# Residual-stream tiles moved from fixed SBUF storage to shared slots with a DRAM copy, plus a paced operand prefetch

A Trainium2 kernel in Tile, reviewed for correctness before it was run.

## The reference

~~~python
import jax, jax.numpy as jnp
from jax import lax
import numpy as np
D_MODEL = 1024
BATCH = 1
SEQ = 512
DEPTH = 2
CHUNK = 64
PLE_DIM = 256
D_FF = 2816
CONV_W = 4
RET_HEADS = 4
RET_DK = 64
RET_DV = 64
RET_W = RET_HEADS * RET_DV
LRU_W = 384
LRU_BLOCKS = 6
LRU_BLOCK = LRU_W // LRU_BLOCKS
LRU_C = 8.0
GDN_HEADS = 6
GDN_DK = 64
GDN_DV = 64
GDN_W = GDN_HEADS * GDN_DV
D_MIX = RET_W + LRU_W + GDN_W
IN_WIDTHS = (RET_W, RET_W, RET_W, RET_W, LRU_W, LRU_W, GDN_W, GDN_W, GDN_W, GDN_W, GDN_HEADS, GDN_HEADS)
D_IN = sum(IN_WIDTHS)
ROPE_THETA = 10000.0
ALPHA = (2 * DEPTH) ** 0.25
BETA_INIT = (8 * DEPTH) ** -0.25
LN_EPS = 1e-5
kernel_name = 'hybrid_retention_rglru_gdn_macaron_deepnorm'
def layer_norm(x, g, b):
    xf = x.astype(jnp.float32)
    mu = jnp.mean(xf, -1, keepdims=True)
    var = jnp.mean(jnp.square(xf - mu), -1, keepdims=True)
    return ((xf - mu) * lax.rsqrt(var + LN_EPS) * g + b).astype(x.dtype)
def head_norm(t, eps=1e-5):
    mu = jnp.mean(t, -1, keepdims=True)
    return (t - mu) * lax.rsqrt(jnp.var(t, -1, keepdims=True) + eps)
def rms_norm(t, g, eps=1e-6):
    return t * lax.rsqrt(jnp.mean(t * t, -1, keepdims=True) + eps) * g
def l2_normalize(t, eps=1e-6):
    return t * lax.rsqrt(jnp.sum(t * t, -1, keepdims=True) + eps)
def swiglu(x, w_gate, w_up, w_down):
    return (jax.nn.silu(x @ w_gate) * (x @ w_up)) @ w_down
def causal_depthwise_conv(x, w, b=None):
    K = w.shape[0]
    S = x.shape[1]
    xp = jnp.pad(x, ((0, 0), (K - 1, 0), (0, 0)))
    y = sum(w[k] * xp[:, k:k + S] for k in range(K))
    return y if b is None else y + b
def rotary(t, positions):
    half = t.shape[-1] // 2
    inv_freq = ROPE_THETA ** (-jnp.arange(half, dtype=jnp.float32) / half)
    ang = positions.astype(jnp.float32)[..., None] * inv_freq
    cos = jnp.cos(ang)[:, :, None, :]
    sin = jnp.sin(ang)[:, :, None, :]
    t1, t2 = t[..., :half], t[..., half:]
    return jnp.concatenate([t1 * cos - t2 * sin, t2 * cos + t1 * sin], -1)
def retention_chunked(q, k, v, positions):
    B, S, H, _ = q.shape
    N = S // CHUNK
    q = rotary(q, positions) * RET_DK ** -0.5
    k = rotary(k, positions)
    log_gamma = jnp.log1p(-jnp.exp2(-5.0 - jnp.arange(H, dtype=jnp.float32)))
    idx = jnp.arange(CHUNK, dtype=jnp.float32)
    intra = jnp.exp(jnp.abs(idx[:, None] - idx[None, :])[None] * log_gamma[:, None, None])
    cross = jnp.exp((idx + 1.0)[None] * log_gamma[:, None])
    tail = jnp.exp((CHUNK - 1.0 - idx)[None] * log_gamma[:, None])
    chunk_decay = jnp.exp(CHUNK * log_gamma)
    qc = q.reshape(B, N, CHUNK, H, RET_DK)
    kc = k.reshape(B, N, CHUNK, H, RET_DK)
    vc = v.reshape(B, N, CHUNK, H, RET_DV)
    scores = jnp.einsum('bnihd,bnjhd->bnhij', qc, kc) * intra
    o_intra = jnp.einsum('bnhij,bnjhe->bnihe', scores, vc)
    kv = jnp.einsum('bnjhd,hj,bnjhe->nbhde', kc, tail, vc)
    def step(state, kv_n):
        return state * chunk_decay[None, :, None, None] + kv_n, state
    _, states = lax.scan(step, jnp.zeros((B, H, RET_DK, RET_DV), jnp.float32), kv)
    o_cross = jnp.einsum('bnihd,hi,nbhde->bnihe', qc, cross, states)
    return (o_intra + o_cross).reshape(B, S, H, RET_DV)
def rg_lru(x, conv_w, conv_b, w_a, b_a, w_x, b_x, lam):
    B, S, _ = x.shape
    x = causal_depthwise_conv(x, conv_w, conv_b)
    xb = x.reshape(B, S, LRU_BLOCKS, LRU_BLOCK)
    r = jax.nn.sigmoid(jnp.einsum('bsgi,gij->bsgj', xb, w_a).reshape(B, S, LRU_W) + b_a)
    i = jax.nn.sigmoid(jnp.einsum('bsgi,gij->bsgj', xb, w_x).reshape(B, S, LRU_W) + b_x)
    log_a = LRU_C * r * jax.nn.log_sigmoid(lam)
    a = jnp.exp(log_a)
    b = jnp.sqrt(-jnp.expm1(2.0 * log_a)) * (i * x)
    def combine(left, right):
        a1, b1 = left
        a2, b2 = right
        return a1 * a2, a2 * b1 + b2
    _, h = lax.associative_scan(combine, (a, b), axis=1)
    return h
def gated_delta_chunked(q, k, v, g, beta):
    B, S, H, DK = q.shape
    DV = v.shape[-1]
    N = S // CHUNK
    def to_chunks(t):
        return jnp.moveaxis(t.reshape(B, N, CHUNK, H, *t.shape[3:]), 3, 2)
    q = to_chunks(q) * DK ** -0.5
    k = to_chunks(k)
    v = to_chunks(v)
    g = to_chunks(g)
    beta = to_chunks(beta)
    gc = jnp.cumsum(g, axis=-1)
    incl = jnp.tril(jnp.ones((CHUNK, CHUNK), bool))
    strict = jnp.tril(jnp.ones((CHUNK, CHUNK), bool), -1)
    decay = jnp.where(incl, jnp.exp(jnp.minimum(gc[..., :, None] - gc[..., None, :], 0.0)), 0.0)
    kk = jnp.einsum('bnhid,bnhjd->bnhij', k, k)
    a_mat = jnp.where(strict, beta[..., :, None] * kk * decay, 0.0) + jnp.eye(CHUNK, dtype=jnp.float32)
    rhs = jnp.concatenate([v * beta[..., None], k * (beta * jnp.exp(gc))[..., None]], -1)
    sol = lax.linalg.triangular_solve(a_mat, rhs, left_side=True, lower=True, unit_diagonal=True)
    u, w = sol[..., :DV], sol[..., DV:]
    qk = jnp.einsum('bnhid,bnhjd->bnhij', q, k) * decay
    q_dec = q * jnp.exp(gc)[..., None]
    g_last = gc[..., -1]
    k_tail = k * jnp.exp(g_last[..., None] - gc)[..., None]
    xs = (jnp.moveaxis(u, 1, 0), jnp.moveaxis(w, 1, 0), jnp.moveaxis(qk, 1, 0),
          jnp.moveaxis(q_dec, 1, 0), jnp.moveaxis(k_tail, 1, 0), jnp.moveaxis(g_last, 1, 0))
    def step(state, inp):
        u_n, w_n, qk_n, qd_n, kt_n, gl_n = inp
        v_new = u_n - jnp.einsum('bhcd,bhde->bhce', w_n, state)
        o = jnp.einsum('bhcd,bhde->bhce', qd_n, state) + jnp.einsum('bhij,bhje->bhie', qk_n, v_new)
        state = state * jnp.exp(gl_n)[..., None, None] + jnp.einsum('bhcd,bhce->bhde', kt_n, v_new)
        return state, o
    _, o = lax.scan(step, jnp.zeros((B, H, DK, DV), jnp.float32), xs)
    return jnp.transpose(o, (1, 0, 3, 2, 4)).reshape(B, S, H, DV)
def hybrid_mixer(x, positions, w_in, ret_norm_g, lru_conv_w, lru_conv_b, lru_w_a, lru_b_a,
                 lru_w_x, lru_b_x, lru_lambda, gdn_conv_w, gdn_a_log, gdn_dt_bias, gdn_norm_g, w_out):
    B, S, _ = x.shape
    h = (x @ w_in).astype(jnp.float32)
    splits = np.cumsum(IN_WIDTHS)[:-1].tolist()
    q_r, k_r, v_r, g_r, x_l, gate_l, q_g, k_g, v_g, z_g, a_g, b_g = jnp.split(h, splits, axis=-1)
    o_r = retention_chunked(q_r.reshape(B, S, RET_HEADS, RET_DK), k_r.reshape(B, S, RET_HEADS, RET_DK),
                            v_r.reshape(B, S, RET_HEADS, RET_DV), positions)
    o_r = head_norm(o_r).reshape(B, S, RET_W) * ret_norm_g * jax.nn.silu(g_r)
    o_l = rg_lru(x_l, lru_conv_w, lru_conv_b, lru_w_a, lru_b_a, lru_w_x, lru_b_x, lru_lambda) * jax.nn.gelu(gate_l)
    qkv = jax.nn.silu(causal_depthwise_conv(jnp.concatenate([q_g, k_g, v_g], -1), gdn_conv_w))
    q_g, k_g, v_g = jnp.split(qkv, 3, axis=-1)
    q_g = l2_normalize(q_g.reshape(B, S, GDN_HEADS, GDN_DK))
    k_g = l2_normalize(k_g.reshape(B, S, GDN_HEADS, GDN_DK))
    v_g = v_g.reshape(B, S, GDN_HEADS, GDN_DV)
    beta = jax.nn.sigmoid(b_g)
    g = -jnp.exp(gdn_a_log) * jax.nn.softplus(a_g + gdn_dt_bias)
    o_g = gated_delta_chunked(q_g, k_g, v_g, g, beta)
    o_g = (rms_norm(o_g, gdn_norm_g) * jax.nn.silu(z_g.reshape(B, S, GDN_HEADS, GDN_DV))).reshape(B, S, GDN_W)
    o = jnp.concatenate([o_r, o_l, o_g], -1).astype(x.dtype)
    return o @ w_out
def setup_inputs(seed: int = 0) -> dict:
    key = jax.random.key(seed)
    counter = [0]
    def nk():
        counter[0] += 1
        return jax.random.fold_in(key, counter[0])
    f32 = jnp.float32
    L = DEPTH
    def nrm(shape, fan_in, scale=1.0):
        return jax.random.normal(nk(), shape, f32) * (scale * fan_in ** -0.5)
    def gain(shape):
        return 1.0 + 0.02 * jax.random.normal(nk(), shape, f32)
    def bias(shape):
        return 0.02 * jax.random.normal(nk(), shape, f32)
    x = jax.random.normal(nk(), (BATCH, SEQ, D_MODEL), f32)
    p = jax.random.normal(nk(), (DEPTH, BATCH, SEQ, PLE_DIM), f32)
    start = jax.random.randint(nk(), (BATCH, 1), 0, 4096, jnp.int32)
    positions = start + jnp.arange(SEQ, dtype=jnp.int32)[None, :]
    a0 = jax.random.uniform(nk(), (L, LRU_W), f32, 0.9, 0.999)
    lru_lambda = jnp.log(a0) - jnp.log1p(-a0)
    gdn_a_log = jnp.log(jax.random.uniform(nk(), (L, GDN_HEADS), f32, 1.0, 16.0))
    dt = jnp.exp(jax.random.uniform(nk(), (L, GDN_HEADS), f32, np.log(1e-3), np.log(1e-1)))
    gdn_dt_bias = dt + jnp.log(-jnp.expm1(-dt))
    return {
        'x': x,
        'p': p,
        'positions': positions,
        'ln_ffn1_g': gain((L, D_MODEL)),
        'ln_ffn1_b': bias((L, D_MODEL)),
        'ffn1_w_gate': nrm((L, D_MODEL, D_FF), D_MODEL),
        'ffn1_w_up': nrm((L, D_MODEL, D_FF), D_MODEL),
        'ffn1_w_down': nrm((L, D_FF, D_MODEL), D_FF, BETA_INIT),
        'w_in': nrm((L, D_MODEL, D_IN), D_MODEL),
        'ret_norm_g': gain((L, RET_W)),
        'lru_conv_w': nrm((L, CONV_W, LRU_W), CONV_W),
        'lru_conv_b': bias((L, LRU_W)),
        'lru_w_a': nrm((L, LRU_BLOCKS, LRU_BLOCK, LRU_BLOCK), LRU_BLOCK),
        'lru_b_a': bias((L, LRU_W)),
        'lru_w_x': nrm((L, LRU_BLOCKS, LRU_BLOCK, LRU_BLOCK), LRU_BLOCK),
        'lru_b_x': bias((L, LRU_W)),
        'lru_lambda': lru_lambda,
        'gdn_conv_w': nrm((L, CONV_W, 3 * GDN_W), CONV_W),
        'gdn_a_log': gdn_a_log,
        'gdn_dt_bias': gdn_dt_bias,
        'gdn_norm_g': gain((L, GDN_DV)),
        'w_out': nrm((L, D_MIX, D_MODEL), D_MIX, BETA_INIT),
        'ln_mix_g': gain((L, D_MODEL)),
        'ln_mix_b': bias((L, D_MODEL)),
        'ffn2_w_gate': nrm((L, D_MODEL, D_FF), D_MODEL),
        'ffn2_w_up': nrm((L, D_MODEL, D_FF), D_MODEL),
        'ffn2_w_down': nrm((L, D_FF, D_MODEL), D_FF, BETA_INIT),
        'ple_w_gate': nrm((L, D_MODEL, D_MODEL), D_MODEL),
        'ple_w_proj': nrm((L, PLE_DIM, D_MODEL), PLE_DIM, BETA_INIT),
        'ln_ffn2_g': gain((L, D_MODEL)),
        'ln_ffn2_b': bias((L, D_MODEL)),
    }
def reference(x, p, positions, ln_ffn1_g, ln_ffn1_b, ffn1_w_gate, ffn1_w_up, ffn1_w_down,
              w_in, ret_norm_g, lru_conv_w, lru_conv_b, lru_w_a, lru_b_a, lru_w_x, lru_b_x, lru_lambda,
              gdn_conv_w, gdn_a_log, gdn_dt_bias, gdn_norm_g, w_out, ln_mix_g, ln_mix_b,
              ffn2_w_gate, ffn2_w_up, ffn2_w_down, ple_w_gate, ple_w_proj, ln_ffn2_g, ln_ffn2_b):
    for i in range(DEPTH):
        x = layer_norm(ALPHA * x + 0.5 * swiglu(x, ffn1_w_gate[i], ffn1_w_up[i], ffn1_w_down[i]),
                       ln_ffn1_g[i], ln_ffn1_b[i])
        mix = hybrid_mixer(x, positions, w_in[i], ret_norm_g[i], lru_conv_w[i], lru_conv_b[i],
                           lru_w_a[i], lru_b_a[i], lru_w_x[i], lru_b_x[i], lru_lambda[i],
                           gdn_conv_w[i], gdn_a_log[i], gdn_dt_bias[i], gdn_norm_g[i], w_out[i])
        x = layer_norm(ALPHA * x + mix, ln_mix_g[i], ln_mix_b[i])
        ffn = 0.5 * swiglu(x, ffn2_w_gate[i], ffn2_w_up[i], ffn2_w_down[i])
        ple = jax.nn.sigmoid(x @ ple_w_gate[i]) * (p[i] @ ple_w_proj[i])
        x = layer_norm(ALPHA * x + ffn + ple, ln_ffn2_g[i], ln_ffn2_b[i])
    return x
_drawn_inputs = setup_inputs
def setup_inputs(seed=0):
    import zlib
    import numpy as np
    out = dict(_drawn_inputs(seed))
    spreads = {}
    factors = {'ret_norm_g': 22.092,
     'lru_conv_b': 6.548,
     'lru_b_a': 188.47,
     'lru_b_x': 57.665,
     'gdn_norm_g': 27.418,
     'lru_w_a': 2.75}
    for name, (base, spread) in spreads.items():
        noise = np.random.default_rng([zlib.crc32(name.encode()), seed]).standard_normal(out[name].shape)
        drawn = base * np.exp(spread * noise) if base else spread * noise
        out[name] = __import__('jax').numpy.asarray(drawn.astype(out[name].dtype))
    for name, factor in factors.items():
        out[name] = (out[name] * factor).astype(out[name].dtype)
    return out
~~~

## The kernel before

This version passed the check below.

Parts that the change does not touch are left out, as marked.

~~~python
import math
from collections import deque
from contextlib import ExitStack
import concourse.bass as bass
import concourse.tile as tile
from concourse import mybir
from concourse._compat import with_exitstack
F32 = mybir.dt.float32
F32R = mybir.dt.float32r
F16 = mybir.dt.float16
I32 = mybir.dt.int32
AF = mybir.ActivationFunctionType
ALU = mybir.AluOpType
AX = mybir.AxisListType
S, D, L, FF = 512, 1024, 2, 2816
MT = FF // 128
ALPHA = (2 * L) ** 0.25
LN_EPS = 1e-5
LAG = 7
GROUP = 2
NSLOT = 40
NRAW = 4
TARGET = 14.0
LEVELS = (2, 4, 8, 16, 32, 64)
HOP = 110.0
BACKLOG = 1800.0
GUARD = 6
ROOM_D = 4
ROOM_1, ROOM_2, ROOM_3, ROOM_O, ROOM_R = 5, 4, 3, 2, 5
INORDER = True
PAIRS = (1, 2, 3, 0)
ORDER = "qxlrzg"
C_ID, C_U, C_V, C_STR, C_ONE, C_LV = 0, 128, 256, 384, 512, 640
C_PR = C_LV + 128 * 7
C_RT = C_PR + 128
N_RT = 4 * 128 + 2 * 128 + 4
C_FR = C_RT + N_RT
NC_ = C_FR + 1
V_GC, V_LC, V_LB, V_BA, V_BX, V_LAM, V_RN, V_GN, V_AL, V_DT, NV = 0, 36, 48, 51, 54, 57, 60, 62, 63, 69, 75
class Slots:
    def __init__(self, pool, n, pre):
        self.pool, self.pre = pool, pre
        self.free = deque(range(n))
        self.at = {}
        self.count = 0
    def get(self, shape, dtype):
        assert self.free, f"no {self.pre} slot left"
        i = self.free.popleft()
        self.count += 1
        t = self.pool.tile(shape, dtype, tag=f"{self.pre}{i}", name=f"{self.pre}{i}_{self.count}")
        self.at[id(t)] = (i, t)
        return t
    def put(self, *tiles):
        for t in tiles:
            self.free.append(self.at.pop(id(t))[0])
class Halves:
    def __init__(self, slots):
        self.slots = slots
        self.open = {}
        self.at = {}
    def get(self, dtype, cols=512, kind=F32):
        lst = self.open.setdefault(kind, [])
        if lst:
            t, j = lst.pop()
        else:
            t = self.slots.get([128, 2, 512], kind)
            t_id = id(t)
            self.at[t_id] = [t, 2]
            lst.append((t, 1))
            j = 0
        ap = t[:, j, :]
        if dtype != kind:
            ap = ap.bitcast(dtype)
        return Half(self, t, j, ap[:, 0:cols], kind)
    def put(self, h):
        lst = self.open.setdefault(h.kind, [])
        lst.append((h.tile, h.j))
        if sum(1 for t, _ in lst if t is h.tile) == 2:
            self.open[h.kind] = [e for e in lst if e[0] is not h.tile]
            self.slots.put(h.tile)
class Half:
    def __init__(self, owner, t, j, ap, kind):
        self.owner, self.tile, self.j, self.ap, self.kind = owner, t, j, ap, kind
    def put(self):
        self.owner.put(self)
@with_exitstack
def tile_trunk(ctx: ExitStack, tc: tile.TileContext, a, out):
    nc = tc.nc
    PSUM = bass.MemoryType.PSUM
    cpool = ctx.enter_context(tc.tile_pool(name="const", bufs=1))
    rpool = ctx.enter_context(tc.tile_pool(name="raw", bufs=NRAW))
    spool = ctx.enter_context(tc.tile_pool(name="slots", bufs=1))
    small = ctx.enter_context(tc.tile_pool(name="small", bufs=2))
    ppool = ctx.enter_context(tc.tile_pool(name="psum", bufs=1, space=PSUM))
    slots = Slots(spool, NSLOT, "s")
    ps = Slots(ppool, 8, "p")
    halves = Halves(slots)
    def bank(dtype=F32):
        return ps.get([128, 512] if dtype == F32 else [128, 1024], dtype)
    class Ctx:
        def __init__(self, t=0.0, e=None, gen=None):
            self.t, self.t0, self.gen, self.done = t, t, gen, False
    clk = dict(P=0.0, D=0.0, A=0.0, G=0.0)
    cur = [Ctx()]
# ... lines 105 to 192 left out
    def ts(out, in0, s1, op0, s2=None, op1=None, eng=None):
        if op1 is None:
            (eng or nc.vector).tensor_scalar(out=out, in0=in0, scalar1=s1, scalar2=None, op0=op0)
        else:
            (eng or nc.vector).tensor_scalar(out=out, in0=in0, scalar1=s1, scalar2=s2, op0=op0, op1=op1)
        ew(eng, 100, size(out) * 0.6, out, in0, *[x for x in (s1, s2) if x is not None and not isinstance(x, float)])
    def cp(out, in_, eng=None):
        (eng or nc.vector).tensor_copy(out=out, in_=in_)
        ew(eng, 70, size(out), out, in_)
    def rsum(out, in_):
        nc.vector.tensor_reduce(out=out, in_=in_, axis=AX.X, op=ALU.add)
        ew(None, 70, size(in_), out, in_)
    def pmm(out, lhsT, rhs, ns, start=True, stop=True):
        nc.tensor.matmul(out=out, lhsT=lhsT, rhs=rhs, start=start, stop=stop)
        spend("P", ns, [out], [lhsT, rhs])
# ... lines 208 to 210 left out
    def step(th):
        keep = cur[0]
        cur[0] = th
        th.t0 = clk["P"]
        try:
            next(th.gen)
        except StopIteration:
            th.done = True
            side.remove(th)
        cur[0] = keep
    def spawn(gen, t=None, urgent=False):
        th = Ctx(clk["P"] if t is None else t, "P", gen)
        th.urgent = urgent
        side.append(th)
        return th
    def poll():
        p = clk["P"]
        for th in list(side):
            if th.t + HOP <= clk["P"] and (th.urgent or max(clk["D"], clk["A"]) <= p + BACKLOG) and not th.done:
                step(th)
    def wait_until(cond):
        while not cond():
            assert side, "nothing left to wait for"
            n = emitted[0]
            for th in sorted(side, key=lambda th: th.t):
                clk["P"] = max(clk["P"], th.t + HOP)
                step(th)
                if emitted[0] != n:
                    break
            else:
                assert any(th.done for th in side) or cond() or emitted[0] != n or len(side) == 0, "stuck"
    def wait(ths):
        wait_until(lambda: all(th.done for th in ths))
    def mm(out, lhsT, rhs, start, stop, ns, resumed=False):
        nc.tensor.matmul(out=out, lhsT=lhsT, rhs=rhs, start=start, stop=stop, skip_group_check=resumed)
        clk["P"] = place("P", available("P", [lhsT, rhs]), ns)
        for b in blocks(out):
            ready[b] = (clk["P"], "P")
        while adds and adds[0][0] <= clk["P"]:
            add_one()
        if side:
            poll()
    def f32(ap):
        return ap.bitcast(F32)
    SUB, ADD, MUL, MAX, MIN, POW = ALU.subtract, ALU.add, ALU.mult, ALU.max, ALU.min, ALU.pow
    cst = cpool.tile([128, C_LV], F32, name="cst")
    frq = cpool.tile([128, 1], F32, name="frq")
    vecs = cpool.tile([128, L, NV], F32, name="vecs")
    half_neg = cpool.tile([128, 1], F32, name="half_neg")
    lvm = cpool.tile([128, 7, 128], F16, name="lvm")
    prot = cpool.tile([128, 128], F32R, name="prot")
    id16 = cpool.tile([128, 128], F16, name="id16")
    cosT = cpool.tile([128, S], F32, name="cosT")
    sinT = cpool.tile([128, S], F32, name="sinT")
    xt = [cpool.tile([128, D], F32, name=f"x{t}") for t in range(4)]
    cvr = cpool.tile([128, 128], F32R, name="cvr")
    nea = cpool.tile([128, L, 6], F32, name="nea")
    m8 = cpool.tile([128, 2, L, 3], F32, name="m8")
    sstate = cpool.tile([128, 3, 128], F32, name="sstate")
    ident = cst[:, C_ID:C_ID + 128]
    cu = cst[:, C_U:C_U + 128]
    cv = cst[:, C_V:C_V + 128]
    cones = cst[:, C_ONE:C_ONE + 128]
    def bc4(ap):
        return ap.unsqueeze(1).to_broadcast([128, 4, 128])
    loads = []
    steps = []
    plains = deque()
    COST = dict(plain=2, P1=2, P2=2, B11=1, B2a=2, B2b=0, sum1=1, Ta=2, sum2=1, Tb=2)
    US = 1.44
    def plain(src, n):
        plains.append(len(loads))
        steps.append(("plain", len(loads), n))
        loads.append(src)
    def add_gu(l, w, group):
        for m in range(MT):
            j = len(loads)
            blocks4 = w[l, m].rearrange("p (g k c) -> p k g c", g=2, k=2)
            loads.append(blocks4[:, 0])
# ... lines 290 to 302 left out
    for l in range(L):
        gu_at["ln_ffn1", l] = add_gu(l, a["wgu1"], GROUP)
        add_rows(a["ffn1_w_down"][l], MT)
        for c in (0, 804, 1608):
            n = min(804, 2144 - c)
            plain(a["win_tm"][l][:, c:c + n], n)
        for c in range(12):
# ... lines 310 to 315 left out
        add_rows(a["ffn2_w_down"][l], MT)
    readers = [0] * len(loads)
    for c, j, n in steps:
        if c in ("plain", "P1", "B11", "sum1", "sum2"):
            readers[j] += 1
        if c in ("P2", "B2a", "B2b", "sum1", "sum2"):
            readers[j + 1] += 1
    st = dict(loaded=0, step=0, us=0.0)
    spare = [0]
    in_mixer = [False]
    raws = {}
    sums = {}
    ops = {}
    adds = deque()
    class Operand:
        def __init__(self, tiles, hi, lo, uses, us):
            self.tiles, self.hi, self.lo, self.uses, self.us, self.t = tiles, hi, lo, uses, us, 0.0
    def raw_tile():
        r = rpool.tile([128, 1024], F32, tag="raw", name="raw")
        raws[st["loaded"]] = r
        st["loaded"] += 1
        return r
    def load_more():
        while st["loaded"] < len(loads) and (st["loaded"] < NRAW or readers[st["loaded"] - NRAW] == 0):
            src = loads[st["loaded"]]
            r = raw_tile()
            dst = r.rearrange("p (g c) -> p g c", g=2) if len(src.shape) == 3 else r[:, 0:src.shape[1]]
            nc.sync.dma_start(out=dst, in_=src)
            raws.pop(st["loaded"] - 1 - NRAW, None)
            if st["loaded"] == 12:
                consts()
                spawn(rotary_tables())
            if st["loaded"] in (24, 27, 30, 33):
                t = (st["loaded"] - 24) // 3
                nc.sync.dma_start(out=xt[t], in_=a["x"][t * 128:(t + 1) * 128, :])
    def add_one():
        _, out, in_, j = adds.popleft()
        keep = cur[0]
        cur[0] = Ctx()
        nc.gpsimd.dma_start(out=out, in_=in_, accum_op=ADD)
        spend("G", 900.0, [], [out])
        t = clk["G"] + 5000.0
        for b in blocks(out):
            ready[b] = (t, "Q")
        cur[0] = keep
        readers[j] -= 1
        load_more()
    def low(hi, lo, w, dma, j):
        if dma and not any(th.urgent for th in side):
            act(lo, w, scale=-1.0)
            readers[j] += 1
            adds.append((cur[0].t, lo, w, j))
            cur[0].t += 6000.0
        else:
            tt(lo, w, f32(hi), SUB)
    def new_op(key, tiles, pairs, us):
        o = Operand(tiles, None, None, len(pairs), us)
        for (nm, hi, lo) in pairs:
            ops[key + (nm,)] = (o, hi, lo)
            st["us"] += us
        return o
    def step_one():
        c, j, n = steps[st["step"]]
        st["step"] += 1
        keep = cur[0]
        cur[0] = Ctx()
        load_more()
# ... lines 383 to 392 left out
        elif c in ("P1", "P2"):
            w = ra if c == "P1" else rb
            hi = slots.get([128, 1024], F32R)
            lo = slots.get([128, 1024], F32R)
            for s in (slice(0, 512), slice(512, 1024)) if st["step"] < 3 else (slice(0, 1024),):
                act(hi[:, s], w[:, s])
                low(hi[:, s], lo[:, s], w[:, s], n, j + int(c == "P2"))
# ... lines 400 to 433 left out
        else:
            hi = slots.get([128, 2, 512], F32R)
            lo = slots.get([128, 2, 512], F32R)
            t = sums[j]
            act(hi, t)
            tt(lo, t, f32(hi), SUB)
            if c == "Tb":
                slots.put(sums.pop(j))
            o = new_op((j,), [hi, lo], [(nm, hi[:, i, :], lo[:, i, :]) for i, nm in enumerate(("T1", "T2") if c == "Ta" else ("T3", "T4"))], US)
        if o is not None:
            o.t = cur[0].t
        load_more()
        cur[0] = keep
    def can_step(keep=0):
        return st["step"] < len(steps) and len(slots.free) >= COST[steps[st["step"]][0]] + keep + spare[0]
    def prefetch(us, keep=0, most=100):
        while most and st["us"] < us and can_step(keep):
            step_one()
            most -= 1
    def operand(key, us, most, keep=0):
        while key not in ops:
            if not can_step():
                wait_until(lambda: can_step() or not side)
            step_one()
        o, hi, lo = ops.pop(key)
        while any(x[1].tensor.name == lo.tensor.name for x in adds):
            add_one()
        st["us"] -= o.us
        clk["P"] = max(clk["P"], o.t + HOP)
        prefetch(us, keep, most)
        def done():
            o.uses -= 1
            if o.uses == 0:
                slots.put(*o.tiles)
        return hi, lo, done
    def take(us=5.0):
        hi, lo, _ = operand((plains.popleft(), "plain"), us, 100)
        return hi, lo
    xh, xl = [None] * 4, [None] * 4
    def fm(dst, w, c0, c1):
        hi = w[0].rearrange("p (k c) -> p k c", k=8)
        lo = w[1].rearrange("p (k c) -> p k c", k=8)
        ns = (c1 - c0) * 0.4167 + 13.3
        for k in range(8):
            h = xh[k // 2][:, k % 2, c0:c1]
            e = xl[k // 2][:, k % 2, c0:c1]
            mm(dst, hi[:, k, :], h, k == 0, False, ns)
            mm(dst, hi[:, k, :], e, False, False, ns)
            mm(dst, lo[:, k, :], h, False, k == 7, ns)
        begin()
    quad = {}
# ... lines 485 to 517 left out
    def product(dst, w, nm, start):
        q = quad[nm]
        for k in range(4):
            h, e = q[k // 2][:, k % 2, 0, :], q[k // 2][:, k % 2, 1, :]
            c = slice(k * 128, (k + 1) * 128)
            mm(dst, w[0][:, c], h, start and k == 0, False, 120.0, not start)
            mm(dst, w[0][:, c], e, False, False, 120.0, not start)
            mm(dst, w[1][:, c], h, False, k == 3, 120.0, not start)
        begin()
    def rows(acc, w, lh, ll, tiles, first, last, cs=(0, 1)):
        for t in tiles:
            h, e = lh(t), ll(t)
            for c in cs:
                mm(acc[t][c], h, w[0][:, c * 512:(c + 1) * 512], first, False, 218)
            for c in cs:
                mm(acc[t][c], h, w[1][:, c * 512:(c + 1) * 512], False, False, 218)
            for c in cs:
                mm(acc[t][c], e, w[0][:, c * 512:(c + 1) * 512], False, last, 218)
        begin()
    def get_acc(acc, tiles):
        for t in tiles:
            wait_until(lambda: len(ps.free) >= 2)
            acc[t] = [bank(), bank()]
    def x_part(k, t, i):
# ... lines 542 to 552 left out
    def room(n):
        while len(slots.free) + len(halves.open.get(F32, ())) // 2 < n:
            yield
    def free_bank(n=0):
        while len(ps.free) <= n:
            yield
    def load_gb(l, nm):
        g = slots.get([128, D], F32)
        b = slots.get([128, D], F32)
        nc.sync.dma_start(out=g, in_=a[nm + "_g"][l, :].partition_broadcast(128))
        nc.sync.dma_start(out=b, in_=a[nm + "_b"][l, :].partition_broadcast(128))
        return [g, b, 4]
    def rsqrt(dst, src, add, mul=None):
        if mul is None:
            ts(dst, src, add, ADD)
        else:
            ts(dst, src, mul, MUL, add, ADD)
        e = half_neg
        if len(dst.shape) == 2:
            e = e.to_broadcast(list(dst.shape))
        nc.gpsimd.tensor_tensor(out=dst, in0=dst, in1=e, op=POW)
        spend("G", 300 + 165 * size(dst), [dst], [dst])
    def new_xT():
        for kp in range(4):
            xh[kp] = slots.get([128, 2, 512], F32R)
            xl[kp] = slots.get([128, 2, 512], F32R)
    def free_xT():
        for kp in range(4):
            slots.put(xh[kp], xl[kp])
            xh[kp] = xl[kp] = None
    def norm(t, acc, c, gb, out=None, halves_done=None, kind="whole"):
        x = xt[t]
        bs = small.tile([128, 2, 6], F32, tag="bs", name="bs")
        mv = small.tile([128, 2], F32, tag="mv", name="mv")
        rs = small.tile([128, 1], F32, tag="rs", name="rs")
        for h in range(2):
            while halves_done is not None and halves_done[0] <= h:
                yield
            s = slice(h * 512, (h + 1) * 512)
            stt(x[:, s], acc[h], c / ALPHA, x[:, s], MUL, ADD)
            ps.put(acc[h])
            if halves_done is not None:
                nc.vector.bn_stats(out=bs[:, h, :], in_=x[:, s])
        yield
        if halves_done is None:
            for h in range(2):
                nc.vector.bn_stats(out=bs[:, h, :], in_=x[:, h * 512:(h + 1) * 512])
        nc.vector.bn_aggr(out=mv, in_=bs)
        spend("D", 1300, [mv], [x])
        rsqrt(rs, mv[:, 1:2], LN_EPS / ALPHA ** 2)
        yield
        if halves_done is not None:
            for h in range(2):
                s = slice(h * 512, (h + 1) * 512)
                stt(x[:, s], x[:, s], mv[:, 0:1], gb[0][:, s], SUB, MUL)
                stt(x[:, s], x[:, s], rs, gb[1][:, s], MUL, ADD)
                nc.sync.dma_start(out=out[t * 128:(t + 1) * 128, s], in_=x[:, s])
            slots.put(gb[0], gb[1])
            return
# ... lines 612 to 615 left out
        if gb[2] == 0:
            slots.put(gb[0], gb[1])
        if out is not None:
            nc.sync.dma_start(out=out[t * 128:(t + 1) * 128, :], in_=x)
            return
        yield
        names = [f"A{1 + t // 2}{q}" for q in (1, 2)]
        keep_raw, parts = kind != "whole", True
        while kind == "whole" and xh[0] is None:
            if len(slots.free) >= 8:
                new_xT()
            else:
                yield
        while kind != "whole" and names[0] not in quad and names[0] not in xr:
            if len(slots.free) >= 4 * parts + 2 * keep_raw:
                for nm in names:
                    if parts:
# ... lines 633 to 635 left out
            else:
                yield
        c = slice(t * 128, (t + 1) * 128) if kind == "whole" else slice(t % 2 * 128, t % 2 * 128 + 128)
        for q in range(2):
            yield from free_bank()
            p = bank()
            pv = p.rearrange("p (k t) -> p k t", k=4)
            for k in range(4):
                f = (4 * q + k) * 128
                ptr(pv[:, k, :], x[:, f:f + 128], ident)
            for i in range(2):
                src = pv[:, 2 * i:2 * i + 2, :]
                if kind == "whole":
                    hi, lo = xh[2 * q + i][:, :, c], xl[2 * q + i][:, :, c]
                elif parts:
                    hi, lo = (quad[names[q]][i][:, :, j, c] for j in range(2))
                else:
                    continue
                act(hi, src)
                tt(lo, src, f32(hi), SUB)
            if keep_raw:
                act(xr[names[q]][:, :, c], pv)
            ps.put(p)
            yield
    def swiglu(l, nm, pend, out=None, kind="whole"):
        h = [None] * MT
        class Unit:
            def __init__(self, m):
                wait_until(lambda: len(ps.free) >= 2)
                self.m, self.b, self.cd = m, bank(), bank()
                self.e = [halves.get(F32) for _ in range(3)]
                (self.s1, self.g2), (self.u2, self.u3), (self.s5, _) = ((e.ap[:, 0:256], e.ap[:, 256:512]) for e in self.e)
                self.done = set()
            def run(self, nm):
                x = dict(B11="A11", T1="S1", T2="S2", B22="S4", T3="S3", B21="A12", T4="A22")[nm]
                b = self.b[:, 0:256]
                d, c = (self.cd[:, 0:256], self.cd[:, 256:512]) if self.cd is not None else (None, None)
                dst = dict(T1=d, B22=d, B21=c).get(nm, b)
                hi, lo, done = operand((first + 2 * self.m, nm), *ahead)
                product(dst, (hi, lo), x, nm in ("B11", "T1", "B21"))
                done()
                if nm == "B11":
# ... lines 678 to 684 left out
                elif nm == "B21":
                    tt(self.s1, c, self.s1, ADD)
                elif nm == "T3":
                    tt(self.u3, b, self.s5, ADD)
                else:
                    act(self.s1, self.s1, AF.Silu)
                    act(self.g2, b, AF.Silu)
                self.done.add(nm)
                if {"B21", "B22", "T1"} <= self.done and self.cd is not None:
                    ps.put(self.cd)
                    self.cd = None
                if len(self.done) == 7:
                    ps.put(self.b)
                    hh = h[self.m] = self.e[0]
                    tt(hh.ap, hh.ap, self.e[1].ap, MUL)
                    self.e[1].put()
                    self.e[2].put()
        first = gu_at[nm, l]
        ahead = (TARGET, 2, 2)
        def part(m, i, ws):
            wait_until(lambda: len(ps.free) >= 1)
            b = bank()
            for c in (1, 2):
                for k in (1, 2):
                    key = f"B{k}{c}"
                    if i == 1:
                        ws[m, key] = operand((first + 2 * m, key), *ahead)
                    hi, lo, done = ws[m, key]
                    product(b[:, c * 256 - 256:c * 256], (hi, lo), f"A{i}{k}", k == 1)
                    done()
            sg = halves.get(F32)
            s = slice(i * 256 - 256, i * 256)
            act(sg.ap[:, 0:256], b[:, 0:256], AF.Silu)
            tt(h[m].ap[:, s], sg.ap[:, 0:256], b[:, 256:512], MUL)
            sg.put()
            ps.put(b)
        m0 = 0
        if pend is not None:
            m0 = GROUP
            ws = {}
# ... lines 725 to 728 left out
            if "A21" not in quad:
                split_quad("A21", xr["A21"])
                split_quad("A22", xr["A22"])
            more = spawn(combine(), urgent=True)
            for m in range(m0):
                part(m, 2, ws)
# ... lines 735 to 737 left out
        for m in range(m0, MT):
            u = Unit(m)
            for c in ("B11", "T1", "T4", "T2", "B22", "B21", "T3"):
                if c != "T4":
                    u.run(c)
                elif last is not None:
                    last.run("T4")
            last = u
# ... lines 746 to 753 left out
        def down(m, tiles, cs=(0, 1)):
            rows(acc, ws[m],
                 lambda t: hs[m][:, 0, t * 128:(t + 1) * 128],
                 lambda t: hs[m][:, 1, t * 128:(t + 1) * 128], tiles, m == 0, m == MT - 1, cs)
        def drop(m):
            slots.put(*ws.pop(m))
            slots.put(hs[m])
        get_acc(acc, (0, 1))
        split_h(0)
        for j in range(MT):
            ws[j] = take()
            if j:
                if j + 1 < MT:
                    split_h(j + 1)
                down(j, (0, 1))
            else:
                split_h(1)
                down(0, (0, 1))
                last.run("T4")
                free_quads()
            if j >= LAG:
                if j == LAG:
                    get_acc(acc, (2, 3))
                if j == LAG + 3:
                    gb = load_gb(l, nm)
                if j == MT - 1:
                    ths = [spawn(norm(t, acc[t], 0.5, gb, out, kind=kind), urgent=True) for t in (0, 1)]
                down(j - LAG, (2, 3))
                drop(j - LAG)
        prefetch(10.0)
        for t in (2, 3):
            if out is not None and t == 3:
                count = [0]
                ths.append(spawn(norm(t, acc[t], 0.5, gb, out, count), urgent=True))
                for c in range(2):
                    for m in range(MT - LAG, MT):
                        down(m, (t,), (c,))
                    count[0] += 1
                break
            for m in range(MT - LAG, MT):
                down(m, (t,))
                if t == 3:
                    drop(m)
                    if xh[0] is not None or kind != "whole" and "A11" in quad:
                        prefetch(14.0, 4)
            ths.append(spawn(norm(t, acc[t], 0.5, gb, out, kind=kind), urgent=True))
        wait(ths[0:2])
        return ths[2:]
    def conv(dst, p, taps, bias=None, before=None):
        n = p.shape[1]
        if bias is None:
            act(dst, p, AF.Copy, scale=taps[:, 3:4])
        else:
            act(dst, p, AF.Identity, scale=taps[:, 3:4], bias=bias)
        for k in (2, 1, 0):
            s = 3 - k
            stt(dst[:, s:n], p[:, 0:n - s], taps[:, k:k + 1], dst[:, s:n], MUL, ADD)
            if before is not None:
                stt(dst[:, 0:s], before[:, 3 - s:3], taps[:, k:k + 1], dst[:, 0:s], MUL, ADD)
    def softplus(dst, src, n):
        t = small.tile([128, 5, n], F32, tag=f"sp{n}", name="sp")
# ... lines 815 to 828 left out
    def mixer(l, pend):
        vec = vecs[:, l, :]
        vr = slots.get([128, 4, 256], F32)
        ab = small.tile([128, 4, 12], F32, tag="ab", name="ab")
# ... lines 833 to 838 left out
        tails = small.tile([128, 6, 3], F32, tag="tails", name="tails")
# ... lines 840 to 843 left out
        def tm_part(half):
            for t in (2 * half, 2 * half + 1):
                wait_until(lambda: len(ps.free) >= 1)
                p = bank()
                for k in range(8):
                    w = wtm[k // 3]
                    c0 = (k % 3) * 268
                    h, e = x_hi(k, t), x_lo(k, t)
                    mm(p[:, 0:268], h, w[0][:, c0:c0 + 268], k == 0, False, 116)
                    mm(p[:, 0:268], h, w[1][:, c0:c0 + 268], False, False, 116)
                    mm(p[:, 0:268], e, w[0][:, c0:c0 + 268], False, k == 7, 116)
                begin()
                cp(ab[:, t, :], p[:, 256:268])
                act(vr[:, t, :], p[:, 0:256])
                ps.put(p)
        def decays(half):
            u = small.tile([128, 8, 12], F32, tag="sc", name="sc", bufs=4)
# ... lines 861 to 873 left out
            gr = small.tile([128, 2, 12], F32R, tag="gr", name="gr")
# ... lines 875 to 906 left out
        def kv_part(i, w, half):
            wait_until(lambda: len(ps.free) >= 1)
            p = bank()
            c0 = 256 * half
# ... lines 911 to 925 left out
        def delta(hp, half):
# ... lines 927 to 951 left out
            rk = small.tile([128, 4], F32, tag="rk", name="rk", bufs=6)
# ... lines 953 to 989 left out
            T, TT = hb[0].ap[:, 0:512], hb[0].ap[:, 512:1024]
# ... lines 991 to 1037 left out
            R = halves.get(F32)
# ... lines 1039 to 1047 left out
            X = halves.get(F32)
# ... lines 1049 to 1083 left out
            rq = small.tile([128, 4], F32, tag="rq", name="rq", bufs=6)
# ... lines 1085 to 1153 left out
            fs = small.tile([128, 2, 4], F32, tag="fs", name="fs", bufs=6)
            O = ob.ap[:, 0:256]
# ... lines 1156 to 1234 left out
        def retention():
# ... lines 1236 to 1324 left out
            ss = [small.tile([128, 2, 8], F32, tag=f"ss{half}", name="ss", bufs=1) for half in range(2)]
# ... lines 1326 to 1364 left out
        def unit(fn):
            wait_until(lambda: len(slots.free) >= 3 or not side)
            w = take()
            wait_until(lambda: len(ps.free) >= 1)
            p = bank()
            fm(p, w, 0, S)
# ... lines 1371 to 1399 left out
        for i in range(6):
            kv_part(i, wkv[i], 1)
            if i >= 3:
                there[1, i - 3] = True
            slots.put(*wkv[i])
        def q_conv(i):
# ... lines 1406 to 1419 left out
        def rotated(p):
# ... lines 1421 to 1425 left out
            def turn():
# ... lines 1427 to 1429 left out
                p2 = bank()
                pmm(p2, prot, w[:, 0, :], 218, True, False)
                pmm(p2, prot, w[:, 1, :], 218, False, True)
                tt(t2.ap, p2, sinT, MUL)
                ps.put(p2)
# ... lines 1435 to 1441 left out
        for block in ORDER:
# ... lines 1443 to 1453 left out
            elif block == "r":
                for i in range(4):
                    wait_until(lambda: len(slots.free) >= 5 or not side)
                    unit(rotated)
                parts["ret"] = spawn(retention())
# ... lines 1459 to 1462 left out
                for i in range(2):
                    gs[i] = unit(pointwise(AF.Silu))
        free_xT()
        acc = [None] * 4
        ws = {}
        ks = [2 * c + j for c in PAIRS for j in range(2)]
        def need(k, deltas):
            th = parts["ret"] if k < 2 else parts["lru"] if k < 5 else deltas[k - 5]
            wait([th])
        def wo(k, tiles):
            rows(acc, ws[k],
                 lambda t: oT[k][:, 0, t * 128:(t + 1) * 128],
                 lambda t: oT[k][:, 1, t * 128:(t + 1) * 128], tiles, k == ks[0], k == ks[7])
        get_acc(acc, (0, 1))
        spare[0] = 4
        for k in ks:
            need(k, first)
            ws[k] = take()
            wo(k, (0, 1))
        spare[0] = 0
        in_mixer[0] = False
        gb = load_gb(l, "ln_mix")
        ths = [spawn(norm(t, acc[t], 1.0, gb, kind="both"), urgent=True) for t in (0, 1)]
        for t in (2, 3):
            get_acc(acc, (t,))
            for k in ks:
                need(k, second)
                wo(k, (t,))
                if t == 3:
                    slots.put(*ws[k])
                    slots.put(oT[k])
            ths.append(spawn(norm(t, acc[t], 1.0, gb, kind="both"), urgent=True))
        wait(ths[0:2])
        return ths[2:]
    def embed(l, pend):
        pts = slots.get([128, 2, S], F32)
        nc.sync.dma_start(out=pts, in_=a["pT"][l])
        ph = slots.get([128, 2, S], F32R)
        pl = slots.get([128, 2, S], F32R)
        wg, wp = [], []
        def blocks():
            while len(slots.free) < 10:
                yield
            yield from combine()
        for half in range(2):
# ... lines 1508 to 1513 left out
            for k in range(8):
                if half == 0:
                    wg.append(take())
                rows(acc, wg[k], lambda t: x_hi(k, t), lambda t: x_lo(k, t), tiles, k == 0, k == 7)
                if half:
                    slots.put(*wg[k])
                    if k > 3 and mix.done:
                        prefetch(10.0, 8, 2)
                if half == 0 and k == 3:
                    act(ph, pts)
                    tt(pl, pts, f32(ph), SUB)
# ... lines 1525 to 1530 left out
                    ps.put(acc[t][h])
            get_acc(acc, tiles)
            for k in range(2):
                if half == 0:
                    wp.append(take())
                rows(acc, wp[k], lambda t: ph[:, k, t * 128:(t + 1) * 128],
                     lambda t: pl[:, k, t * 128:(t + 1) * 128], tiles, k == 0, k == 1)
                if half:
                    slots.put(*wp[k])
                    if mix.done:
                        prefetch(10.0, 6, 2)
            for t in tiles:
                for h in range(2):
                    s = slice(h * 512, (h + 1) * 512)
                    stt(sg[t][:, s], sg[t][:, s], 1.0 / ALPHA, acc[t][h], MUL, MUL)
                    ps.put(acc[t][h])
                tt(xt[t], xt[t], sg[t], ADD)
                slots.put(sg[t])
        slots.put(ph, pl)
        wait([mix])
    def rotary_tables():
        f_ = slots.get([128, 2, S], F32)
        t_ = slots.get([128, 2, S], F32)
        ang, r = f_[:, 0, :], f_[:, 1, :]
        kh, kl = t_[:, 0, :], t_[:, 1, :]
        cur[0].t += 20000.0
        yield
        nc.gpsimd.tensor_copy(out=lvm, in_=lv0[:, 0:896].rearrange("p (i c) -> p i c", i=7))
        act(prot, lv0[:, 896:1024])
        slots.put(lv0)
        nc.gpsimd.tensor_copy(out=id16, in_=ident)
        nc.gpsimd.tensor_copy(out=cvr, in_=cv)
        act(nea, vecs[:, :, V_AL:V_AL + 6], AF.Exp)
        ts(nea, nea, -1.0, MUL, eng=nc.gpsimd)
        c8 = small.tile([128, L, 3], F32, tag="c8", name="c8", bufs=1)
        ts(c8, vecs[:, :, V_LAM:V_LAM + 3], -1.0, MUL)
        c8 = c8.rearrange("p l i -> p (l i)")
# ... lines 1568 to 1600 left out
        slots.put(pi_, f_, t_)
    if True:
        def load_x(nm):
            xr[nm] = slots.get([128, 4, 256], F32)
            t, k = (int(c) - 1 for c in nm[1:])
            nc.sync.dma_start(out=xr[nm], in_=a["xT"][:, 4 * k:4 * k + 4, 256 * t:256 * t + 256])
        def consts():
            nc.sync.dma_start(out=vecs, in_=a["vecs"].rearrange("l p n -> p l n"))
            nc.sync.dma_start(out=cst, in_=a["cst"][:, 0:C_LV])
            nc.sync.dma_start(out=lv0, in_=a["cst"][:, C_LV:C_RT])
            nc.sync.dma_start(out=frq, in_=a["cst"][:, C_FR:C_FR + 1])
        lv0 = slots.get([128, 1024], F32)
        first = [raw_tile() for _ in range(4)]
        def load_part(i, c):
            nc.sync.dma_start(out=first[i][:, c * 512:c * 512 + 512], in_=loads[i][:, c])
        load_x("A11")
        load_part(0, 0)
# ... lines 1618 to 1627 left out
        pi_ = slots.get([128, 2, S], I32)
        nc.sync.dma_start(out=pi_[:, 0, :], in_=a["positions"][0, :].partition_broadcast(128))
        nc.vector.memset(half_neg, -0.5)
        split_quad("A11", xr["A11"])
# ... lines 1632 to 1642 left out
def _constants(np):
# ... lines 1644 to 1664 left out
    c[:, C_FR] = np.tile((10000.0 ** -half.astype(np.float64)).astype(np.float32), 4)
# ... lines 1666 to 1708 left out
def kernel(**inputs):
# ... lines 1710 to 1716 left out
    for name, arr in _lay_out(_np, inputs).items():
        arrays[f"in_{name}_dram"] = arr
        aps[name] = nc.dram_tensor(f"in_{name}_dram", arr.shape, _mybir.dt.from_np(arr.dtype), kind="ExternalInput").ap()
    out = nc.dram_tensor("out_0_dram", (S, D), F32, kind="ExternalOutput").ap()
# ... lines 1721 to 1725 left out
~~~

## The change

The four residual tiles `xt` no longer occupy constant SBUF for the whole kernel. Each is fetched into a general slot shortly before its norm and written back to a DRAM tile `xd[t]` once nothing needs it on chip. The 16 KiB per partition this frees becomes four more shared slots (`NSLOT` 40 to 44), so prefetch and the mixer have more room while `x` is absent. A `pace` argument also makes the gate/up products convert one operand at a time when enough work is already queued.

~~~diff
--- before.py
+++ after.py
@@ -17,9 +17,9 @@
 ALPHA = (2 * L) ** 0.25
 LN_EPS = 1e-5
 LAG = 7
 GROUP = 2
-NSLOT = 40
+NSLOT = 44
 NRAW = 4
 TARGET = 14.0
 LEVELS = (2, 4, 8, 16, 32, 64)
 HOP = 110.0
@@ -261,9 +261,12 @@
     prot = cpool.tile([128, 128], F32R, name="prot")
     id16 = cpool.tile([128, 128], F16, name="id16")
     cosT = cpool.tile([128, S], F32, name="cosT")
     sinT = cpool.tile([128, S], F32, name="sinT")
-    xt = [cpool.tile([128, D], F32, name=f"x{t}") for t in range(4)]
+    dpool = ctx.enter_context(tc.tile_pool(name="kept", bufs=1, space=bass.MemoryType.DRAM))
+    xd = [dpool.tile([128, D], F32, name=f"xd{t}") for t in range(4)]
+    xt = [None] * 4
+    x_in = [True] * 4
     cvr = cpool.tile([128, 128], F32R, name="cvr")
     nea = cpool.tile([128, L, 6], F32, name="nea")
     m8 = cpool.tile([128, 2, L, 3], F32, name="m8")
     sstate = cpool.tile([128, 3, 128], F32, name="sstate")
@@ -344,11 +347,8 @@
             raws.pop(st["loaded"] - 1 - NRAW, None)
             if st["loaded"] == 12:
                 consts()
                 spawn(rotary_tables())
-            if st["loaded"] in (24, 27, 30, 33):
-                t = (st["loaded"] - 24) // 3
-                nc.sync.dma_start(out=xt[t], in_=a["x"][t * 128:(t + 1) * 128, :])
     def add_one():
         _, out, in_, j = adds.popleft()
         keep = cur[0]
         cur[0] = Ctx()
@@ -449,9 +449,9 @@
     def prefetch(us, keep=0, most=100):
         while most and st["us"] < us and can_step(keep):
             step_one()
             most -= 1
-    def operand(key, us, most, keep=0):
+    def operand(key, us, most, keep=0, pace=100):
         while key not in ops:
             if not can_step():
                 wait_until(lambda: can_step() or not side)
             step_one()
@@ -459,9 +459,9 @@
         while any(x[1].tensor.name == lo.tensor.name for x in adds):
             add_one()
         st["us"] -= o.us
         clk["P"] = max(clk["P"], o.t + HOP)
-        prefetch(us, keep, most)
+        prefetch(us, keep, most if st["us"] < 5.0 else min(most, pace))
         def done():
             o.uses -= 1
             if o.uses == 0:
                 slots.put(*o.tiles)
@@ -579,8 +579,16 @@
     def free_xT():
         for kp in range(4):
             slots.put(xh[kp], xl[kp])
             xh[kp] = xl[kp] = None
+    def fetch_x(t):
+        xt[t] = slots.get([128, D], F32)
+        nc.sync.dma_start(out=xt[t], in_=a["x"][t * 128:(t + 1) * 128, :] if x_in[t] else xd[t])
+        x_in[t] = False
+    def keep_x(t):
+        nc.sync.dma_start(out=xd[t], in_=xt[t])
+        slots.put(xt[t])
+        xt[t] = None
     def norm(t, acc, c, gb, out=None, halves_done=None, kind="whole"):
         x = xt[t]
         bs = small.tile([128, 2, 6], F32, tag="bs", name="bs")
         mv = small.tile([128, 2], F32, tag="mv", name="mv")
@@ -655,8 +663,10 @@
                 tt(lo, src, f32(hi), SUB)
             if keep_raw:
                 act(xr[names[q]][:, :, c], pv)
             ps.put(p)
+            if q == 1 and kind != "both":
+                keep_x(t)
             yield
     def swiglu(l, nm, pend, out=None, kind="whole"):
         h = [None] * MT
         class Unit:
@@ -699,9 +709,9 @@
                     tt(hh.ap, hh.ap, self.e[1].ap, MUL)
                     self.e[1].put()
                     self.e[2].put()
         first = gu_at[nm, l]
-        ahead = (TARGET, 2, 2)
+        ahead = (TARGET, 2, 2, 1)
         def part(m, i, ws):
             wait_until(lambda: len(ps.free) >= 1)
             b = bank()
             for c in (1, 2):
@@ -775,8 +785,10 @@
                 if j == LAG:
                     get_acc(acc, (2, 3))
                 if j == LAG + 3:
                     gb = load_gb(l, nm)
+                if LAG + 4 <= j < LAG + 8:
+                    fetch_x(j - LAG - 4)
                 if j == MT - 1:
                     ths = [spawn(norm(t, acc[t], 0.5, gb, out, kind=kind), urgent=True) for t in (0, 1)]
                 down(j - LAG, (2, 3))
                 drop(j - LAG)
@@ -1477,15 +1489,24 @@
         spare[0] = 4
         for k in ks:
             need(k, first)
             ws[k] = take()
+            for t in (0, 1):
+                if xt[t] is None and len(slots.free) >= 5 + spare[0]:
+                    fetch_x(t)
             wo(k, (0, 1))
         spare[0] = 0
         in_mixer[0] = False
+        for t in (0, 1):
+            if xt[t] is None:
+                wait_until(lambda: slots.free)
+                fetch_x(t)
         gb = load_gb(l, "ln_mix")
         ths = [spawn(norm(t, acc[t], 1.0, gb, kind="both"), urgent=True) for t in (0, 1)]
         for t in (2, 3):
             get_acc(acc, (t,))
+            wait_until(lambda: slots.free)
+            fetch_x(t)
             for k in ks:
                 need(k, second)
                 wo(k, (t,))
                 if t == 3:
@@ -1545,8 +1566,9 @@
                     stt(sg[t][:, s], sg[t][:, s], 1.0 / ALPHA, acc[t][h], MUL, MUL)
                     ps.put(acc[t][h])
                 tt(xt[t], xt[t], sg[t], ADD)
                 slots.put(sg[t])
+                keep_x(t)
         slots.put(ph, pl)
         wait([mix])
     def rotary_tables():
         f_ = slots.get([128, 2, S], F32)
~~~

## The check

The check is the build for the chip, then a run in the instruction-level simulator with its race detector on. The run must end, and the outputs must be finite and agree with the reference within bounds. The ways it can end:

A. it passes
B. a data race: two accesses to the same memory (SBUF, PSUM or DRAM) that nothing orders, a PSUM bank conflict among them
C. a semaphore race: a wait that different increments can meet, or an increment or clear that is not ordered with a wait and can change what the wait sees
D. deadlock or hang: instructions wait on each other for ever, whether the build finds the cycle, the simulator stops, or the run times out
E. NaN or inf turns up in an output or on the way
F. wrong values: finite, but they differ from the reference by more than the check allows
G. a read of memory that was never written or still holds another tile's data, or an access out of bounds
H. the build refuses the kernel: no space, an operand or instruction that the hardware rules do not allow, or a check of the builder such as low-precision accumulation
I. the chip stops the program with an error

## The review, before the run

**SBUF size.** Four `[128, D]` fp32 tiles leave `cpool` and four slot tags enter. Each is 4 KiB per partition, so the total is unchanged. The `xd` tiles do not share storage, and neither did the old `x{t}` tiles, which had distinct names in a `bufs=1` pool.

**Lifetime of `xt[t]`.**
- ffn1, layer 0: `LAG + 4 <= j < LAG + 8` is j = 11..14 and fetches t = 0..3. The norms for t = 0, 1 are spawned at j = 21, so `x = xt[t]` is never None.
- The first fetch reads `a["x"]` and clears `x_in[t]`. Each later fetch reads `xd[t]`, which the ffn1 norm has written by then. No unwritten DRAM is read.
- The "whole" norm calls `keep_x(t)` after both `q` groups have emitted their `ptr` reads. No later line of that generator touches `x`.
- Mixer norms use `kind="both"` and skip the write-back. `embed` adds into `xt[t]` and then calls `keep_x(t)`, and ffn2 fetches again.
- The last ffn2 returns through `out` and holds its slots to the end, which is harmless.
- ffn2 of layer 0 must pass a non-"whole" kind other than "both". With `"both"`, `keep_x` is skipped and layer 1 fetches a stale `xd`. The call is not shown. The default `kind="whole"` and the separate test `kind != "both"` suggest a third name.

**Ordering.** `xd[t]` is a Tile tile. The write in `keep_x` and the read in `fetch_x` are a tracked RAW pair, and the next write is a tracked WAR. A slot returned by `slots.put(xt[t])` with its store in flight is protected by the release, which depends on that DMA. Every access to the old tile is emitted before the new tile's first write, so no slot cycle appears. SP may stall on a `keep_x`, but only behind work that was emitted earlier.

**Slots in `swiglu`.** `fetch_x` has no guard there.
- At j = 11: 8 held operands take 16 slots and `hs` 4..12 takes 9. Nine remaining `h` halves take about 5 or 6, `gb` takes 2 and prefetch 2 to 4. That is at most about 37, plus one for `x`.
- At j = 14, `h` needs about 3 or 4 slots and `x` holds 4, so the total is about 40 of 44.
- At j = 21, `x` holds 4, which leaves the old 40. "whole" norms still find the 8 slots they wait for.

**Slots in the mixer.** `ws` takes 16, `oT` 8, `gb` 2 and a prefetched operand about 2.
- With xt 0 and 1 fetched there are 14 left for second-half deltas and held inputs. The old figure was 12.
- After the t = 0, 1 norms take 6 and xt[2] takes 1, 7 remain against the old 6.
- Before `fetch_x(3)` all deltas are done. Use is 16+8+2+2+6+3 = 37, so 7 are free. No `mm` runs between spawning norm 2 and this fetch. If two banks are free, norm 2 cannot take its 6 slots first.
- `load_gb` still takes 2 slots unguarded. The preceding loop steps operands only with `spare[0] = 4` kept, and early fetches require 9 free.

**Slots in `embed`.** With all four `xt` held, 40 slots remain as before, and `keep_x` then returns more. In general free slots equal the old count plus 4 minus the `x` tiles held, for the same consumption.

**Numerics.** The DRAM round trip is an fp32 copy with no cast. `pace` only changes how many operands are converted per call. PSUM use and accumulation groups are untouched.

**Waits.** `wait_until(lambda: slots.free)` needs side work that returns slots. The deltas are that work, and capacity is never below the old one. Thread timing does change, though: a norm that takes 6 slots earlier than before could starve a delta at `room(...)`.

**Least trusted place.** The slot accounting at the end of `mixer`, from the fetch of xt[0] and xt[1] through `load_gb` to `fetch_x(3)`. It rests on counts partly in hidden code. Second is the hidden ffn2 `kind`.

Chances: A 0.71, B 0.04, C 0.01, D 0.06, E 0.01, F 0.06, G 0.02, H 0.08, I 0.01.

Forecast: A.

## The result

The version passed the check. It also gave the right result on a Trainium2 chip.

## Why

**Slot counts are settled when the program is built.** `Slots.get` asserts `no ... slot left`, and `wait_until` asserts `nothing left to wait for` and `stuck`. These run in Python while the instructions are emitted, on modelled clocks and not on data. The build succeeded, so none of them fired. The budget makes that likely: `NSLOT` grew by four and at most four `xt` tiles are held. For the same other use, the free count is therefore at least the old one. The other use need not stay the same, because `prefetch` and the side threads take slots that an absent `x` leaves free. The unguarded `fetch_x(j - LAG - 4)` in `swiglu` and the unguarded `load_gb` in `mixer` rest on this budget and on what those takers leave. Moving the tiles into slots without raising `NSLOT` could have met the assertion. The exact margin is not shown, because it depends on omitted code.

**Each fetch reads the current residual.** Two places in the code store a tile.
- The ffn norm calls `keep_x(t)` under `if q == 1 and kind != "both"`.
- `embed` calls `keep_x(t)` right after `tt(xt[t], xt[t], sg[t], ADD)`.

As far as the printed code and the correct output show, each matching `fetch_x(t)` is emitted after its store: mixer after ffn1, ffn2 after `embed`, and layer 1 ffn1 after layer 0 ffn2. Had `embed` lacked its call, ffn2 would have fetched the older ffn1 result into a new slot and lost the old slot for good. Without `x_in[t] = False`, every fetch would have read the input `x` again. The second slip gives finite wrong values. The first does too, unless the lost slots stop the build first.

**Layer 0 ffn2 must not use `"both"`.** The call is omitted. With that kind the store would be skipped, and layer 1 would fetch the value `embed` had left, without the ffn2 norm. The outputs agreed with the reference, which is strong evidence against it.

**The slot is not given back early.** In `norm` the store comes after both `q` groups have emitted their transposes `ptr(pv[:, k, :], x[:, f:f + 128], ident)`, and nothing later in that generator reads `x`. At `q == 0` the tile would have been released with half of its transposes still to be emitted. For the mixer the guard `kind != "both"` keeps the tile on chip, because `embed` reads `xt[t]` afterwards. Without the guard `embed` would have met None.

**Store and fetch are ordered by tracked dependencies.** `xd[t]` is a pool tile, so the fetch depends on the store, and the next store depends on the fetch. The store reads the slot, so the slot's next owner cannot write before that DMA is done. Sharing the sync queue would not be enough: the Trainium skill's page "DMA: Bandwidth & Descriptors" says that a later DMA can read bytes an earlier one has not yet landed, unless it waits for the completion semaphore. Memory without tracking would have left that open.

**The first read is not of unwritten DRAM.** `fetch_x` takes `a["x"]` while `x_in[t]` is true. The trips j = 11 to 14 of layer 0 ffn1 clear the four flags, one tile each.

**Numerics.** The round trip copies fp32 to fp32. The fourth entry of `ahead` lands on `pace`, which limits how many steps `prefetch` takes once `st["us"]` is at least 5.0. By its timing it can change which route of `low` a conversion takes, and both routes subtract the rounded operand from the full one.

No run with a part left out is shown, so which of these lines is indispensable is reasoning, not run. Whether the change made the kernel faster is not shown either.

## On a chip

The simulator runs one timing of the stores and fetches of `xd[t]`, with a race detector that reported no unordered access, while on the chip DMA completion times can differ. The skill page "DMA: Bandwidth & Descriptors" says that the ordering a kernel author has between a DMA write and a later DMA that reads it is the completion semaphore. The version also gave the right result on a Trainium2 chip, but that result alone does not cover every timing.

## The review in hindsight

The review was right. Its deciding steps were the walk of each `xt[t]` from fetch to store through a layer, and the rule that "free slots equal the old count plus 4 minus the `x` tiles held, for the same consumption". They carry most of the argument on stale data and slot exhaustion but do not close it: the first still needs the omitted ffn2 call, and consumption need not stay the same when `prefetch` finds more free slots.

It also named the omitted ffn2 `kind` as a condition and drew a third value from `kind != "both"`. The correct output supports that the kind is not `"both"`; it does not show that a third value exists.

One argument was weaker than it needed to be. For `fetch_x(3)` it leaned on "If two banks are free, norm 2 cannot take its 6 slots first". By its own count 7 slots were free, so norm 2 could have taken 6 and still left the one needed. Besides, `wait_until(lambda: slots.free)` stands before that fetch. The remaining worry, that a norm takes slots earlier and starves a delta, was left open. The code shown does not close it; the successful build does.

## What to carry to other kernels

When a permanent on-chip buffer becomes one that is stored and fetched again, list every place that modifies it and check that a store follows before the next fetch, with the first fetch taking the original source. Check that the slot is given back only after the last read has been emitted. Compare the slots added with the most tiles held at once, check whether a prefetch or another thread can use up the slots that an absent tile leaves free, and look first at allocations that have no guard. Order a DRAM round trip by a tracked dependency or by a wait for the full count of the store's completion semaphore, never by a shared queue.
